# A change to a kernel

A Trainium2 kernel in Tile for eight cores. Each change is traced through the code before it is run; then its result is given, and at the end why.

## The inputs

From the reference program:

~~~python
D_MODEL = 1024
BATCH = 1
SEQ = 512
DEPTH = 2
CHUNK = 64
Q_BLOCK = 128
D_MIX = D_MODEL
MLA_HEADS = 8
QK_NOPE = 64
QK_ROPE = 32
V_DIM = 64
Q_LORA = 256
KV_LORA = 128
ROPE_THETA = 10000.0
SGU_GROUPS = 4
SGU_GROUP_DIM = 64
SGU_WIDTH = SGU_GROUPS * SGU_GROUP_DIM
SGU_BLOCK = 128
LRU_HEADS = 4
LRU_HEAD_DIM = 64
LRU_WIDTH = LRU_HEADS * LRU_HEAD_DIM
CONV_W = 4
LRU_C = 8.0
D_IN = Q_LORA + KV_LORA + QK_ROPE + 2 * SGU_WIDTH + 2 * LRU_WIDTH
IN_SPLITS = (Q_LORA,
             Q_LORA + KV_LORA,
             Q_LORA + KV_LORA + QK_ROPE,
             Q_LORA + KV_LORA + QK_ROPE + SGU_WIDTH,
             Q_LORA + KV_LORA + QK_ROPE + 2 * SGU_WIDTH,
             Q_LORA + KV_LORA + QK_ROPE + 2 * SGU_WIDTH + LRU_WIDTH)
D_FF = 2816
N_EXPERTS = 8
TOP_K = 2
D_FF_EXPERT = 1408
N_DENSE = (DEPTH + 1) // 2
N_MOE = DEPTH // 2
NEG_INF = -1e30
kernel_name = "hybrid_mla_sgu_rglru_moe_trunk"
~~~

The reference program's inputs, by name, type and shape, before any split over the cores:

~~~text
x: bfloat16 [1, 512, 1024]
c: bfloat16 [1, 1024]
w_mod: bfloat16 [2, 1024, 6144]
b_mod: bfloat16 [2, 6144]
pre_mix_g: bfloat16 [2, 1024]
post_mix_g: bfloat16 [2, 1024]
w_in: bfloat16 [2, 1024, 1440]
q_norm_g: bfloat16 [2, 256]
w_uq: bfloat16 [2, 256, 768]
kv_norm_g: bfloat16 [2, 128]
w_ukv: bfloat16 [2, 128, 1024]
sgu_ln_g: bfloat16 [2, 256]
sgu_ln_b: bfloat16 [2, 256]
sgu_w: bfloat16 [2, 4, 128, 128]
sgu_b: bfloat16 [2, 4, 128]
conv_w: bfloat16 [2, 4, 256]
conv_b: bfloat16 [2, 256]
lru_wa: bfloat16 [2, 4, 64, 64]
lru_ba: bfloat16 [2, 256]
lru_wx: bfloat16 [2, 4, 64, 64]
lru_bx: bfloat16 [2, 256]
lru_lambda: bfloat16 [2, 256]
w_o: bfloat16 [2, 1024, 1024]
pre_ffn_g: bfloat16 [2, 1024]
post_ffn_g: bfloat16 [2, 1024]
ffn_w_gate: bfloat16 [1, 1024, 2816]
ffn_w_up: bfloat16 [1, 1024, 2816]
ffn_w_down: bfloat16 [1, 2816, 1024]
moe_router: bfloat16 [1, 1024, 8]
moe_w_gate: bfloat16 [1, 8, 1024, 1408]
moe_w_up: bfloat16 [1, 8, 1024, 1408]
moe_w_down: bfloat16 [1, 8, 1408, 1024]
~~~

## The kernel

This version passes the check below. Parts that the changes do not touch are left out, as marked.

~~~python
import ml_dtypes
import numpy as np
import concourse.bass as bass
import concourse.tile as tile
from concourse import mybir
dt = mybir.dt
AF = mybir.ActivationFunctionType
OP = mybir.AluOpType
AX = mybir.AxisListType
F32, F16, B16, F32R = dt.float32, dt.float16, dt.bfloat16, dt.float32r
ALL = ("core_a", "core_b", "hbm")
PAIR = ("core_a", "core_b")
GROUPS = [list(range(8))]
HV = ((0, 4), (4, 8))
DEP = mybir.DependencyInfo(mybir.DependencyClass.Sync, mybir.DependencyReason.DATA)
T = 64
NEG = -1e30
CAPS = (224, 256, 320, 512)
# ... lines 19 to 48 left out
def _tables():
    pos = np.arange(512, dtype=np.float32)
    inv = (10000.0 ** (-np.arange(0, 32, 2, dtype=np.float32) / 32)).astype(np.float32)
    ang = (inv[:, None] * pos[None, :]).astype(np.float32)
# ... lines 53 to 58 left out
    for r in range(8):
        half = r % 2
        base = 64 * (r - half)
        for s in range(128):
            tok = base + s
            R, rem = tok // 64, tok % 64
            core[r, s, (rem % 4) * 128 + 16 * R + rem // 4] = 1.0
# ... lines 66 to 69 left out
        core[r, :, 672:800] = np.triu(np.ones((128, 128), np.float32), 1)
# ... lines 71 to 79 left out
def kernel(tc, ins, outs):
    nc = tc.nc
    V, S, P, TE, SY = nc.vector, nc.scalar, nc.gpsimd, nc.tensor, nc.sync
# ... lines 83 to 93 left out
    ):
        def ps(bank, shape, dtype=F32):
            return PS.tile(shape, dtype, name=f"b{bank}", tag=f"b{bank}")
        def exchange(dst, src, **kw):
            with tc.collective(replica_groups=GROUPS, shared_outs=[dst], sems=1) as cc:
                (sem,) = cc.sems
                inc = cc.remote_dma_broadcast_einops(dst, src, remote_sem=sem, **kw)
                cc.wait_inc(sem, inc, acquire=[dst])
        def exchange2(pairs, kw=None, **one):
            kw = kw or one
            with tc.collective(replica_groups=GROUPS, shared_outs=[d for d, _ in pairs], sems=len(pairs)) as cc:
                kws = [kw] * len(pairs) if isinstance(kw, dict) else kw
                incs = [cc.remote_dma_broadcast_einops(d, v, remote_sem=sem, **w) for (d, v), sem, w in zip(pairs, cc.sems, kws)]
                for (d, _), sem, inc in zip(pairs, cc.sems, incs):
                    cc.wait_inc(sem, inc, acquire=[d])
        def warm(n):
            pw = ps(7, [128, 512])
            for i in range(n):
                TE.matmul(pw[:], ones16[:], wrow[:], start=True, stop=True)
        def ld(out_, in_, after=None, eng=None):
            i = (eng or SY).dma_start(out=out_, in_=in_)
            if after is not None:
# ... lines 116 to 118 left out
        def bulk(out_, in_, after):
            i = ld(out_, in_, after)
            if len(flow) >= 4:
                tc.add_manual_dep(i.ins, flow[-4].ins.name, DEP, reason="few bulk loads in flight")
            flow.append(i)
        regions = []
        def ordered(on):
            if on:
                regions.append(tc.manual_schedule())
# ... lines 128 to 132 left out
        rows = C.tile([96, 128], B16, name="rows")
        xin = A.tile([64, 1024], B16, name="xin")
        idb = C.tile([128, 128], B16, name="idb")
        id16 = C.tile([128, 128], F16, name="id16")
        wmod = []
        w_in, w_o, w_os = [], [], []
        def load_wmod(l, after=None):
            wmod.append(W.tile([128, 8, 768], B16, name=f"wmod{l}", tag="wmod"))
            v = ins["w_mod"][l].rearrange("(k p) n -> p k n", p=128)
            if after is None:
# ... lines 143 to 147 left out
        def load_win(l, after=None, parts=None):
            if len(w_in) <= l:
                w_in.append(W.tile([128, 8, 1440], B16, name=f"w_in{l}", tag="w_in"))
# ... lines 151 to 157 left out
        def load_wo(l, after=None):
            w_o.append(W.tile([96, 8, 1024], B16, name=f"w_o{l}", tag="w_o"))
            w_os.append(W.tile([128, 2, 1024], B16, name=f"w_os{l}", tag="w_os"))
            v = ins["w_o"][l]
# ... lines 162 to 164 left out
            for k in range(2):
                bulk(w_os[l][:, k, :], vs[:, k, :], after)
            for k in range(0, 8, 2):
                bulk(w_o[l][0:64, k:k + 2, :], va[:, k:k + 2, :], after)
            for k in range(0, 8, 4):
                bulk(w_o[l][64:96, k:k + 4, :], vb[:, k:k + 4, :], after)
# ... lines 171 to 173 left out
        for i, n in enumerate(("pre_mix_g", "post_mix_g", "pre_ffn_g", "post_ffn_g")):
            ld(rows[20 + 16 * i:36 + 16 * i, :], ins[n].rearrange("l (k p) -> (l k) p", p=128), eng=S)
        rowsb = C.tile([16, 128], B16, name="rowsb")
        V.memset(rowsb[:], 0.0)
        ld(rowsb[0:8, 0:64], ins["conv_w"].rearrange("l t c -> (l t) c"), eng=P)
        ld(rowsb[8:10, 0:64], ins["conv_b"][:, :], eng=P)
        for i, n in enumerate(("lru_ba", "lru_bx", "lru_lambda")):
            ld(rowsb[10 + 2 * i:12 + 2 * i, :].rearrange("l (c i) -> l c i", c=4),
               ins[n][:, :].unsqueeze(1).to_broadcast([2, 4, 32]), eng=P)
        ld(rows[84:88, :], ins["q_norm_g"].rearrange("l (k p) -> (l k) p", p=128), eng=P)
        ld(rows[88:90, :], ins["kv_norm_g"][:, :], eng=P)
# ... lines 185 to 191 left out
        coret = C.tile([128, 1040], F16, name="coret")
        ropek, fold, ropeq, id32 = widet[0:64, 0:64], widet[0:64, 64:192], widet[:, 192:704], widet[:, 704:832]
        tri = coret[:, 672:800]
        ones = C.tile([128, 128], B16, name="ones")
        V.memset(ones[:], 1.0)
        wrow = C.tile([128, 512], F16, name="wrow")
        P.iota(wrow[:], [[1, 512]], base=1, channel_multiplier=0, allow_small_or_imprecise_dtypes=True)
        ones16 = C.tile([128, 128], F16, name="ones16")
        V.memset(ones16[:], 1.0)
        onesr = C.tile([128, 2, 128], F32R, name="onesr")
        V.tensor_scalar_mul(onesr[:, 0, :], ones[:], 1.0 / 256)
        V.tensor_scalar_mul(onesr[:, 1, :], ones[:], 1.0 / 128)
        mrow = C.tile([1, 128], B16, name="mrow")
# ... lines 205 to 214 left out
        wuq_b = C.tile([128, 2, 2, 96], B16, name="wuq_b")
        wukv_b = C.tile([128, 2, 128], B16, name="wukv_b")
        wsr = C.tile([64, 2, 4, 128], B16, name="wsr")
        sgb = C.tile([1, 2, 4, 64], B16, name="sgb")
        lng = C.tile([64, 2, 256], B16, name="lng")
        lnb = C.tile([64, 2, 256], B16, name="lnb")
        wcat = C.tile([64, 2, 96], B16, name="wcat")
        router_b = C.tile([128, 8, 8], B16, name="router_b")
        fg = W.tile([128, 8, 352], B16, name="fg")
        fu = W.tile([128, 8, 352], B16, name="fu")
        fd = W.tile([128, 3, 1024], B16, name="fd")
# ... lines 226 to 231 left out
        def load_early(after):
            ld(wcat[:, :, 0:32], ins["lru_wa"].rearrange("l a i j -> i (l a) j"), after)
            ld(wcat[:, :, 32:64], ins["lru_wx"].rearrange("l a i j -> i (l a) j"), after)
            ld(coret[:], c_core[bass.ds(pid, 1), :, :].rearrange("a p n -> (a p) n"), after)
# ... lines 236 to 247 left out
        def load_ffn(after):
# ... lines 249 to 252 left out
            for i, (o, n) in enumerate(FK):
                bulk(fd[0:n, i, :], ins["ffn_w_down"][0][o:o + n, :], after)
        def widen_up():
            for k in range(0, 8, 2):
                P.tensor_copy(fg32[:, k:k + 2, :], fg[:, k:k + 2, :])
            for k in range(0, 8, 2):
                P.tensor_copy(fu32[:, k:k + 2, :], fu[:, k:k + 2, :])
        def widen_down():
            for i, (o, n) in enumerate(FK):
                P.tensor_copy(fd32[0:n, i, :], fd[0:n, i, :])
        def load_moe_up(i, after):
            if not mgu:
                t = W.tile([128, 2, 8, 1408], B16, name="mgu", tag="mgu")
                mgu.extend([t[:, 0], t[:, 1]])
            v = ins[("moe_w_gate", "moe_w_up")[i]][0, 0].rearrange("(k p) n -> p k n", p=128)
            for k in range(8):
                for a in (0, 704):
                    bulk(mgu[i][:, k, a:a + 704], v[:, k, a:a + 704], after)
        def load_moe_down(after):
            md.append(W.tile([128, 11, 1024], B16, name="md", tag="w_in"))
            v = ins["moe_w_down"][0, 0].rearrange("(k p) n -> p k n", p=128)
            for k in range(11):
                bulk(md[0][:, k, :], v[:, k, :], after)
        pr = ps(1, [128, 96], B16)
        TE.transpose(pr[:, 0:20], rows[0:20, :], idb[0:20, 0:20])
        ccol = C.tile([128, 8], F32, name="ccol")
        V.tensor_copy(ccol[:], pr[:, 0:8])
        bmod = C.tile([128, 12], F32, name="bmod")
        V.tensor_copy(bmod[:], pr[:, 8:20])
        th = C.tile([128, 8], F32, name="th")
        S.activation(th[:], ccol[:], AF.Tanh, scale=0.5)
        xT = A.tile([128, 8, T], F32, name="xT")
        px = ps(4, [128, 8, T], B16)
        for k in range(8):
            TE.transpose(px[:, k, :], xin[:, 128 * k:128 * k + 128], idb[0:64, 0:64])
        V.tensor_copy(xT[:], px[:])
        cond = C.tile([128, 8], F32, name="cond")
        V.scalar_tensor_tensor(cond[:], th[:], 1.0, ccol[:], op0=OP.add, op1=OP.mult)
        V.tensor_scalar_mul(cond[:], cond[:], 0.5)
# ... lines 292 to 303 stand in the diff
        gcol = C.tile([128, 96], F32, name="gcol")
        def gains():
# ... lines 306 to 313 stand in the diff
            msum = C.tile([128, 6], F32, name=f"msum{l}")
            V.tensor_reduce(msum[:], pm[:], axis=AX.X, op=OP.add)
            got = V.tensor_tensor(msum[:], msum[:], bmod[:, 6 * l:6 * l + 6], op=OP.add)
            if l == 0:
# ... lines 318 to 323 stand in the diff
            for n, j, g in (("Am", 1, 20), ("Gm", 2, 36), ("Af", 4, 52), ("Gf", 5, 68)):
                v = C.tile([128, 8], F32, name=f"{n}{l}")
                gs = gcol[:, g + 8 * l:g + 8 * l + 8]
                ms = mall[:, 8 * j:8 * j + 8]
                if n[0] == "A":
                    V.scalar_tensor_tensor(v[:], ms, 1.0, gs, op0=OP.add, op1=OP.mult)
                else:
                    got = V.tensor_tensor(v[:], ms, gs, op=OP.mult)
                d[n] = v
            if l == 0:
                load_mid(got)
            d["shm"] = mall[:, 0:8]
            d["shf"] = mall[:, 24:32]
            MOD.append(d)
        modulation(0)
        prb = ps(3, [128, 16], B16)
        TE.transpose(prb[:], rowsb[:], idb[0:16, 0:16])
        gb = C.tile([128, 16], F32, name="gb")
        V.tensor_copy(gb[:], prb[:])
        spl = C.tile([128, 2], F32, name="spl")
        p2sp = C.tile([128, 2], F32, name="p2sp")
        S.activation(spl[:], gb[:, 14:16], AF.Softplus, scale=-1.0)
        V.tensor_scalar_mul(p2sp[:], spl[:], 2.0)
        m4sp = C.tile([128, 2], F32, name="m4sp")
        V.tensor_scalar_mul(m4sp[:], spl[:], -4.0)
        wuq = C.tile([128, 2, 2, 128], F32, name="wuq")
        wukv = C.tile([128, 2, 128], F32, name="wukv")
        wkr = C.tile([128, 2, 8, 64], B16, name="wkr")
        qg = C.tile([128, 2, 3], F32, name="qg")
        sgT = C.tile([128, 2, 4, 4, T], F16, name="sgT")
        Gt = C.tile([64, 2, 4, 96], F16, name="Gt")
        cb16 = C.tile([64, 2], B16, name="cb16")
        bl = C.tile([128, 2, 3], F32, name="bl")
        router = C.tile([128, 8, 8], F32, name="router")
        V.tensor_scalar_mul(qg[:, :, 0:2], gcol[:, 84:88].rearrange("p (l k) -> p l k", l=2), float(96 ** -0.5))
        V.tensor_copy(qg[:, :, 2], gcol[:, 88:90])
        def prep_a(l):
            P.tensor_copy(wuq[:, l, :, 0:96], wuq_b[:, l, :, :])
            P.tensor_copy(wuq[:, l, :, 96:112], wuq_b[:, l, :, 80:96])
            P.tensor_copy(wuq[:, l, :, 112:128], wuq_b[:, l, :, 64:80])
            P.tensor_copy(wukv[:, l, :], wukv_b[:, l, :])
        wms, wts, pjs = {}, {}, {}
        def prep_pool(l):
            P.tensor_copy(wcat[:, l, 64:96], coret[0:64, 640:672])
            wms[l] = A.tile([64, 4, 128], F16, name="wm")
            P.tensor_tensor(wms[l][:], wsr[:, l, :, :], coret[0:64, 512:640].unsqueeze(1).to_broadcast([64, 4, 128]), op=OP.mult)
        def prep_gt(l):
            for tap in range(4):
                V.tensor_scalar_mul(Gt[:, l, tap, :], wcat[:, l, :], gb[0:64, 4 * l + tap:4 * l + tap + 1])
            V.tensor_copy(cb16[:, l:l + 1], gb[0:64, 8 + l:9 + l])
        def prep_turn(l):
            pw = ps(4, [128, 4, T], F16)
            for g in range(4):
                TE.transpose(pw[:, g, :], wms[l][:, g, :], id16[0:64, 0:64])
            wts[l] = A.tile([128, 4, T], F16, name="wt")
            V.tensor_copy(wts[l][:], pw[:])
        def prep_order(l):
            pjs[l] = [ps(4 + j, [128, 4, T]) for j in range(4)]
            for j in range(4):
                TE.matmul(pjs[l][j][:], coret[:, 128 * j:128 * j + 128], wts[l][:], start=True, stop=True)
            pb = ps(0, [128, 3])
            for c in range(4):
                for q in range(3):
                    TE.matmul(pb[32 * c:32 * c + 32, q:q + 1], wcat[:, l, 32 * q:32 * q + 32], cb16[:, l:l + 1], start=True, stop=True)
            V.tensor_tensor(bl[:, l, 0:2], pb[:, 0:2], gb[:, 10 + l:14 + l:2], op=OP.add)
            V.tensor_scalar_mul(bl[:, l, 0:2], bl[:, l, 0:2], 0.5)
            V.tensor_copy(bl[:, l, 2:3], pb[:, 2:3])
        def prep_keep(l):
            for j in range(4):
                S.copy(sgT[:, l, j, :, :], pjs[l][j][:])
        def prep_win(l):
            P.tensor_copy(wkr[:, l, :, 0:32], w_in[l][:, :, 384:416])
            P.tensor_copy(wkr[:, l, :, 32:48], w_in[l][:, :, 400:416])
            P.tensor_copy(wkr[:, l, :, 48:64], w_in[l][:, :, 384:400])
        def bc(col, n=T):
# ... lines 399 to 431 stand in the diff
        thr = C.tile([1, len(CAPS) - 1], F32, name="thr")
        for i, n in enumerate(CAPS[:-1]):
            V.memset(thr[:, i:i + 1], float(n))
        h32 = A.tile([128, 8, T], F32, name="h32")
        hh = A.tile([128, 8, T], F16, name="hh")
        hl = A.tile([128, 8, T], F16, name="hl")
        def phase(name):
            return tc.sbuf_pool(name=name, bufs=1, reuse_waits="tile")
# ... lines 440 to 452 stand in the diff
                for i, hx in enumerate((hh, hl)):
                    for k in range(8):
                        lhs = wi[:, k, 128 * m:128 * m + 128] if m < 3 else wkr[:, l, k, :]
                        TE.matmul(pl[0:n, m, :], lhs, hx[:, k, :], start=(i == 0 and k == 0), stop=(i == 1 and k == 7))
            po = ps(3, [128, 6, T])
            def branch(*ms, po=po):
                for m in ms:
                    c0 = (416, 544, 928, 1056, 1184, 1312)[m]
                    for i, hx in enumerate((hh, hl)):
                        for k in range(8):
                            TE.matmul(po[:, m, :], wi[:, k, c0:c0 + 128], hx[:, k, :], start=(i == 0 and k == 0), stop=(i == 1 and k == 7))
            branch(2)
            lat = A.tile([128, 4, T], F32, name="lat")
            sq = A.tile([128, 3, T], F32R, name="sql")
            S.activation(sq[:], pl[:, 0:3, :], AF.Square)
            krm = A.tile([64, T], F32, name="krm")
            V.tensor_tensor(krm[:], pl[0:64, 3, :], ropek[:], op=OP.mult)
            lg3 = A.tile([128, 3, T], F32, name="lg3")
            V.tensor_tensor(lg3[:], pl[:, 0:3, :], bc(qg[:, l, :]), op=OP.mult)
            ss = ps(0, [128, 3, T])
            TE.matmul(ss[:, 0, :], onesr[:, 0, :], sq[:, 0, :], start=True, stop=False)
            TE.matmul(ss[:, 0, :], onesr[:, 0, :], sq[:, 1, :], start=False, stop=True)
            TE.matmul(ss[:, 1, :], onesr[:, 1, :], sq[:, 2, :], start=True, stop=True)
            TE.matmul(ss[:, 2, :], fold[:], krm[:], start=True, stop=True)
            rs = A.tile([128, 2, T], F32, name="rsl")
            S.activation(rs[:], ss[:, 0:2, :], AF.Abs_reciprocal_sqrt, bias=eps6[:])
            V.tensor_copy(lat[:, 3, :], ss[:, 2, :])
            V.tensor_tensor(lat[:, 0:2, :], lg3[:, 0:2, :], bt(rs[:, 0, :], 2), op=OP.mult)
            last = V.tensor_tensor(lat[:, 2, :], lg3[:, 2, :], rs[:, 1, :], op=OP.mult)
            prep_turn(l)
            LAT = A.tile([128, 4, 8, T], F32, name="LAT")
            exchange(LAT[:], lat[:], repeat="R p s t -> S p s R t")
            if l == 0:
                load_small(last)
            loads(last)
# ... lines 488 to 491 left out
            zs = A.tile([96, 8, T], F16, name="zs")
            for m in range(2):
                for hf in range(2):
                    o = 4 * m + 2 * hf
                    S.copy(zs[0:64, o:o + 2, :], po[64 * hf:64 * hf + 64, 2 + m, :].unsqueeze(1).to_broadcast([64, 2, T]))
# ... lines 497 to 501 left out
            ZR = A.tile([96, 516], F16, name="ZR")
            V.memset(ZR[:, 0:4], 0.0)
            exchange(ZR[:, 4:516].rearrange("p (r t) -> p r t", r=8), zs[:], rearrange="R p S t -> S p R t")
# ... lines 505 to 507 left out
            for i, hx in enumerate((hh, hl)):
# ... lines 509 to 520 left out
            P.tensor_tensor(vs[:], mv[:, 1:2], eps5[0:64, :], op=OP.add)
            P.tensor_tensor(vs[:], vs[:], mhalf[0:64, :], op=OP.pow)
            ys = A.tile([96, 8, T], F16, name="ys")
# ... lines 524 to 528 left out
            V.tensor_tensor(qT[64:128, :], pq[64:128, :], ropeq[64:128, :], op=OP.mult)
            V.tensor_scalar(gv[:], gv[:], mv[:, 0:1], vs[:], op0=OP.subtract, op1=OP.mult)
            V.tensor_tensor(gv[:], gv[:], lng[:, l, :], op=OP.mult)
            v16 = A.tile([64, 256], F16, name="v16")
            V.tensor_tensor(v16[:], gv[:], lnb[:, l, :], op=OP.add)
            VR = A.tile([128, 4, 256], F16, name="VR")
            exchange(VR[:], v16[:], repeat="R (p j) f -> S (R p) j f", sizes={"p": 16})
# ... lines 536 to 546 left out
            zy4 = A.tile([128, 128], F16, name="zy4")
            for c in range(4):
                P.tensor_copy(zy4[32 * c:32 * c + 32, :], ZR[64:96, 4 + 128 * c:132 + 128 * c])
# ... lines 550 to 561 left out
            vv = A.tile([128, 4, 64], F16, name="vv")
            V.tensor_copy(vv[:], pvv[:])
            pes = [A.tile([128, 512], F16, name=f"pe{t}") for t in range(4)]
            sms = [A.tile([128, 1], F32, name=f"sm{t}") for t in range(4)]
            dgs = [A.tile([128, 128], F16, name=f"dg{t}") for t in range(4)]
            pts = [A.tile([128, t + 1, 128], F16, name=f"ptb{t}") for t in range(4)]
            scs = {}
            def scores(t):
# ... lines 570 to 572 left out
                TE.matmul(sc[:, n - 64:n], mrow[:], ones[0:1, 0:64], start=False, stop=True, skip_group_check=True)
# ... lines 574 to 581 left out
            def probs(t, eng):
# ... lines 583 to 585 left out
                (S.copy if eng is S else V.tensor_copy)(pts[t][:, 0:t + 1, :], pt[:, 0:t + 1, :])
# ... lines 587 to 594 left out
            V.scalar_tensor_tensor(xo[:], ti[:], 1.0, tw[:], op0=OP.add, op1=OP.mult)
            V.scalar_tensor_tensor(xo[:], pz[:, 2, :], bl[:, l, 2:3], xo[:], op0=OP.add, op1=OP.mult)
            V.tensor_tensor(xo[:], xo[:], rq[:], op=OP.mult)
# ... lines 598 to 600 left out
            V.scalar_tensor_tensor(xo[:], la[:], 1.0, xo[:], op0=OP.add, op1=OP.mult)
            hs = A.tile([128, 128], F32, name="hs")
            V.tensor_tensor_scan(hs[:], la[:], xo[:], 0.0, op0=OP.mult, op1=OP.add)
# ... lines 604 to 607 left out
            V.tensor_tensor_scan(ap[:], la[:], zer[:], 1.0, op0=OP.mult, op1=OP.add)
            soft(0)
            probs(3, S)
            scale(2)
            scale(1)
            probs(2, V)
            cr = A.tile([128, 1], F32, name="cr")
            V.memset(cr[0:32, :], 0.0)
            for c in range(3):
                o = slice(32 * c, 32 * c + 32)
                V.scalar_tensor_tensor(cr[32 * c + 32:32 * c + 64, :], ap[o, 127:128], cr[o, :], hs[o, 127:128], op0=OP.mult, op1=OP.add)
                if c == 0:
                    scale(0)
            probs(1, S)
            probs(0, V)
            for t in (3, 2, 1, 0):
                values(t)
            soon = A.tile([128, 1], F32, name="arsq")
            S.activation(soon[:], eps6[:], AF.Abs_reciprocal_sqrt)
            V.scalar_tensor_tensor(hs[:], ap[:], cr[:], hs[:], op0=OP.mult, op1=OP.add)
            for c in range(4):
                o = slice(32 * c, 32 * c + 32)
                V.tensor_tensor(ys[64:96, 2 * c:2 * c + 2, :], hs[o, :].rearrange("p (s t) -> p s t", s=2), zy4[o, :].rearrange("p (s t) -> p s t", s=2), op=OP.mult)
            YR = A.tile([96, 8, T], F16, name="YR")
            exchange(YR[:], ys[:], rearrange="R p S t -> S p R t")
            if l == 0:
                widen_down()
                prep_pool(1)
            else:
                P.tensor_copy(router[:], router_b[:])
            pg = ps(4, [128, 2, T])
            for g in range(4):
                o = pg[64 * (g % 2):64 * (g % 2) + 64, g // 2, :]
                for j in range(4):
                    TE.matmul(o, VR[:, j, 64 * g:64 * g + 64], sgT[:, l, j, g, :], start=(j == 0), stop=False)
                TE.matmul(o, ones[0:1, 0:64], sgb[:, l, g, :], start=False, stop=True)
# ... lines 644 to 690 stand in the diff
                if q == 0:
                    load_wo(1, mm)
                    prep_win(1)
            sendt = sends(A, "send")
            for hf in range(2):
                pds = [ps((7, 1, 2, 3)[m], [128, 512]) for m in range(4)]
                for ks in ((0, 1), (2,)):
                    for m in range(4):
                        for i in ks:
                            n = FK[i][1]
                            TE.matmul(pds[m][:], fd32[0:n, i, 512 * hf + 128 * m:512 * hf + 128 * m + 128], act[0:n, i, :], start=(i == 0), stop=(i == 2))
                for m in range(4):
                    dst = sendt[hf][:, :, m, :]
                    src = pds[m][:].rearrange("p (s t) -> p s t", s=8)
                    if m % 2:
# ... lines 706 to 712 stand in the diff
            for k in range(4):
                TE.transpose(pt[:, 128 * k:128 * k + 128], xT[:, 4 * hf + k, :], id32)
# ... lines 715 to 721 stand in the diff
                S.copy(hh[:, a:b, :], h32[:, a:b, :])
            plg = ps(1, [64, 8])
            for k in range(8):
                TE.matmul(plg[:], h32[:, k, :], router[:, k, :], start=(k == 0), stop=(k == 7))
            lg = A.tile([64, 8], F32, name="lg")
            V.tensor_copy(lg[:], plg[:])
            mx = A.tile([64, 8], F32, name="mx")
            V.max(mx[:], lg[:])
            mi = A.tile([64, 8], dt.uint32, name="mi")
            V.max_index(mi[:], mx[:], lg[:])
            mf = A.tile([64, 2], F32, name="mf")
            V.tensor_copy(mf[:], mi[:, 0:2])
            df = A.tile([64, 1], F32, name="df")
            V.tensor_tensor(df[:], mx[:, 1:2], mx[:, 0:1], op=OP.subtract)
            ge = A.tile([64, 1], F32, name="ge")
            S.activation(ge[:], df[:], AF.Exp)
# ... lines 738 to 743 stand in the diff
            V.tensor_scalar_add(g1[:, 0:1], ge[:], 1.0)
            V.reciprocal(g1[:, 0:1], g1[:, 0:1])
            V.tensor_tensor(g1[:, 1:2], g1[:, 0:1], ge[:], op=OP.mult)
            cm = A.tile([64, 2, 8], F32, name="cm")
            for i in range(2):
                V.tensor_scalar(cm[:, i, :], i8[:], mf[:, i:i + 1], g1[:, i:i + 1], op0=OP.is_equal, op1=OP.mult)
# ... lines 750 to 767 stand in the diff
            V.tensor_scalar(hit[:], thr[:], cnt[:], None, op0=OP.is_lt)
# ... lines 769 to 778 stand in the diff
            sgt = A.tile([128, 3, 8, 16, 4], F16, name="sgt")
            ye = A.tile([128, 3, 1024], F16, name="ye")
# ... lines 781 to 796 stand in the diff
                        V.tensor_copy(hs[:, m, first:cap], ph[:, 0:n0])
                for b, (o, n) in enumerate(blocks):
                    pg = ps(0, [128, 4])
                    pst = ps(1, [128, 4, 128], F16)
                    for j in range(4):
                        TE.transpose(pst[0:n, j, :], sel[:, j, o:o + n], id16[:])
                    V.tensor_copy(sgt[0:n, b, :, :, :].rearrange("n r p j -> n (r p) j"), pst[0:n].rearrange("n j q -> n q j"))
                    for j in range(4):
                        TE.matmul(pg[0:n, b:b + 1], sel[:, j, o:o + n], cg16[:, j:j + 1], start=(j == 0), stop=(j == 3))
                    V.tensor_copy(gs[0:n, b:b + 1], pg[0:n, b:b + 1])
                for i in range(11):
                    pgt = ps(2 + 2 * (i % 3), [128, 512])
                    pup = ps(3 + 2 * (i % 3), [128, 512])
                    for w, pq in ((mgu[0], pgt), (mgu[1], pup)):
                        for k in range(8):
                            TE.matmul(pq[:, 0:n0], w[:, k, 128 * i:128 * i + 128], hs[:, k, first:cap], start=(k == 0), stop=(k == 7))
                    sg = sgp[:, i % 2, 0:n0]
                    S.activation(sg, pgt[:, 0:n0], AF.Silu)
                    V.tensor_tensor(act[:, i, 0:n0], sg, pup[:, 0:n0], op=OP.mult)
                for b, (o, n) in enumerate(blocks):
                    for hf in range(2):
                        pd = ps(hf, [128, 512])
                        for i in range(11):
                            TE.matmul(pd[0:n, :], act[:, i, o - first:o - first + n], md[0][:, i, 512 * hf:512 * hf + 512], start=(i == 0), stop=(i == 10))
                        if hf:
                            S.activation(ye[0:n, b, 512:1024], pd[0:n, :], AF.Copy, scale=gs[0:n, b:b + 1])
                        else:
                            V.tensor_scalar_mul(ye[0:n, b, 0:512], pd[0:n, :], gs[0:n, b:b + 1])
                for m in range(8):
                    pd = ps((7, 6, 2, 3)[m % 4], [128, 512])
                    for b, (o, n) in enumerate(blocks):
                        TE.matmul(pd[:], ye[0:n, b, 128 * m:128 * m + 128], sgt[0:n, b, :, :, :].rearrange("n r p j -> n (r p j)"), start=(b == 0), stop=(b == len(blocks) - 1))
                    dst = sendt[m // 4][:, :, m % 4, :]
                    src = pd[:].rearrange("p (s t) -> p s t", s=8)
                    if first:
                        V.tensor_tensor(dst, dst, src, op=OP.add)
                    elif m % 2:
                        S.copy(dst, src)
# ... lines 835 to 840 stand in the diff
            reduce_back(A, "big1", sendt, d["Gf"], done=result)
        prep_win(0)
        prep_pool(0)
        def loads0(i):
            load_ffn(i)
            load_wo(0, i)
            load_wmod(1, i)
        def loads1(i):
            load_moe_up(1, i)
            load_moe_down(i)
        with phase("mix0") as pool:
            mixer(0, pool, loads0)
        with phase("ffn") as pool:
            dense_ffn(pool)
        with phase("mix1") as pool:
            mixer(1, pool, loads1)
        with phase("moe") as pool:
            moe(pool)
        with phase("res") as pool:
            XO = [pool.tile([128, 4, 512], B16, name=f"XO{hf}") for hf in range(2)]
            exchange2([(XO[hf][:], xo[:, 512 * hf:512 * hf + 512]) for hf in range(2)], repeat="R (p j) f -> S (R p) j f", sizes={"p": 16})
            ov = out.rearrange("a (q j) f -> (a q) j f", j=4)
            for hf in range(2):
                SY.dma_start(out=ov[:, :, 512 * hf:512 * hf + 512], in_=XO[hf][:])
        ordered(False)
~~~

## The check

Each version is built for the chip and then run in the instruction-level simulator with its race detector on. The run must end, and the outputs must be finite and agree with the reference within bounds. A version can fail by a data race, a semaphore race, a deadlock, NaN or inf, wrong values, a read of memory that it has not written, or a refusal by the build. The simulator fills memory that was never written with NaN and refuses most reads of bytes that still belong to an earlier tile. Tile gives a tile its slot at its first write; tiles of one tag take their slots in the order in which the code first writes them, while other ready work may be reordered; a deadlock over slots is found when the kernel is built.

## Change 1, to the kernel above

~~~diff
--- before.py
+++ after.py
@@ -292,12 +292,14 @@
         c2 = C.tile([128, 8, 2], F16, name="c2")
         V.tensor_copy(c2[:, :, 0], cond[:])
         V.tensor_tensor(c2[:, :, 1], cond[:], c2[:, :, 0], op=OP.subtract)
-        sqm = A.tile([128, 8, T], B16, name="sqm")
+        sqm = A.tile([128, 8, T], B16, name="sqm", tag="yg")
         for a, b in HV:
             S.activation(sqm[:, a:b, :], xT[:, a:b, :], AF.Square)
         ssm = ps(0, [128, T])
         for i in range(8):
             TE.matmul(ssm[:], ones[:], sqm[:, i, :], start=(i == 0), stop=(i == 7))
+        sxx = A.tile([128, T], F32, name="sxx")
+        V.tensor_copy(sxx[:], ssm[:])
         rsm0 = A.tile([128, T], F32, name="rsm0")
         S.activation(rsm0[:], ssm[:], AF.Abs_reciprocal_sqrt, scale=1.0 / 1024, bias=eps6[:])
         MOD = []
@@ -306,8 +308,8 @@
             pr2 = ps(2, [128, 96], B16)
             TE.transpose(pr2[:, 0:90], rows[0:90, :], idb[0:90, 0:90])
             V.tensor_copy(gcol[:, 0:90], pr2[:, 0:90])
-        def modulation(l):
-            pm = ps(5, [128, 6, 2])
+        def modulation(l, between=None):
+            pm = ps(0 if l else 5, [128, 6, 2])
             for i in range(6):
                 for k in range(8):
                     TE.matmul(pm[:, i, :], wmod[l][:, k, 128 * i:128 * i + 128], c2[:, k, :], start=(k == 0), stop=(k == 7))
@@ -318,6 +320,8 @@
                 load_early(got)
             if l == 0:
                 gains()
+            if between:
+                between()
             mall = C.tile([128, 48], F32, name=f"mall{l}")
             exchange(mall[:].rearrange("p (r i) -> p r i", r=8), msum[:], repeat="R p i -> S p R i")
             d = {}
@@ -399,33 +403,81 @@
             return col.unsqueeze(2).to_broadcast([col.shape[0], col.shape[1], n])
         def bt(row, k=8):
             return row.unsqueeze(1).to_broadcast([row.shape[0], k, row.shape[1]])
-        def rstd_of(src, tag):
+        def sum_sq(y2, tag):
             sq = A.tile([128, 8, T], B16, name="sq" + tag)
-            ss = ps(0, [128, T])
-            for a, b in HV:
-                S.activation(sq[:, a:b, :], src[:, a:b, :], AF.Square)
+            for i, (a, b) in enumerate(HV):
+                S.activation(sq[:, a:b, :], y2[i], AF.Square)
+            return sq
+        def total(bank, weights, sq):
+            ss = ps(bank, [128, T])
             for i in range(8):
-                TE.matmul(ss[:], ones[:], sq[:, i, :], start=(i == 0), stop=(i == 7))
+                TE.matmul(ss[:], weights[:, i, :] if weights is not None else ones[:], sq[:, i, :], start=(i == 0), stop=(i == 7))
+            return ss
+        def rstd(ss, tag):
             rs = A.tile([128, T], F32, name="rs" + tag)
             S.activation(rs[:], ss[:], AF.Abs_reciprocal_sqrt, scale=1.0 / 1024, bias=eps6[:])
             return rs
-        def residual(yps, G, done=None):
-            rs = rstd_of(yps, "r")
+        def residual(y2, G, done):
+            rs = rstd(total(0, None, sum_sq(y2, "r")), "r")
             warm(4)
             yg = A.tile([128, 8, T], F32, name="yg")
-            V.tensor_tensor(yg[:], yps, bc(G[:]), op=OP.mult)
+            for i, (a, b) in enumerate(HV):
+                V.tensor_tensor(yg[:, a:b, :], y2[i], bc(G[:, a:b]), op=OP.mult)
             for a, b in HV:
                 V.tensor_tensor(yg[:, a:b, :], yg[:, a:b, :], bt(rs[:], 4), op=OP.mult)
                 V.tensor_tensor(xT[:, a:b, :], xT[:, a:b, :], yg[:, a:b, :], op=OP.add)
-                if done:
-                    done(a // 4)
-        def modnorm(Acol, sh, h32, rs=None):
-            rs = rs or rstd_of(xT[:], "m")
+                done(a // 4)
+        def modnorm(Acol, sh, dst, rs):
             xr = A.tile([128, 8, T], F32, name="xr")
             V.tensor_tensor(xr[:], xT[:], bc(Acol[:]), op=OP.mult)
             for a, b in HV:
                 V.tensor_tensor(xr[:, a:b, :], xr[:, a:b, :], bt(rs[:], 4), op=OP.mult)
-                V.tensor_tensor(h32[:, a:b, :], xr[:, a:b, :], bc(sh[:, a:b]), op=OP.add)
+                V.tensor_tensor(dst[:, a:b, :], xr[:, a:b, :], bc(sh[:, a:b]), op=OP.add)
+        def premix(pool, G, Acol, tags=("xg", "g2b")):
+            xa = h32
+            xg = pool.tile([128, 8, T], F32, name="xg", tag=tags[0])
+            ga = pool.tile([128, 8], F32, name="ga")
+            g2 = pool.tile([128, 8], F32, name="g2")
+            g2b = pool.tile([128, 8, 128], B16, name="g2b", tag=tags[1])
+            V.tensor_tensor(g2[:], G[:], G[:], op=OP.mult)
+            V.tensor_tensor(ga[:], G[:], Acol[:], op=OP.mult)
+            V.tensor_tensor(xg[:], xT[:], bc(G[:]), op=OP.mult)
+            V.tensor_tensor(xa[:], xT[:], bc(Acol[:]), op=OP.mult)
+            P.tensor_copy(g2b[:], bc(g2[:], 128))
+            return xa, xg, ga, g2b
+        def advance(pool, y2, pre, G, tag="xgy"):
+            xa, xg, ga, g2b = pre
+            sq = sum_sq(y2, "r")
+            yg = A.tile([128, 8, T], F32, name="yg")
+            pr = pool.tile([128, 8, T], B16, name="xgy", tag=tag)
+            for i, (a, b) in enumerate(HV):
+                V.tensor_tensor(yg[:, a:b, :], y2[i], bc(ga[:, a:b]), op=OP.mult)
+                V.tensor_tensor(pr[:, a:b, :], y2[i], xg[:, a:b, :], op=OP.mult)
+            rs = rstd(total(0, None, sq), "r")
+            sgg = total(1, g2b, sq)
+            sxy = total(2, None, pr)
+            for a, b in HV:
+                V.tensor_tensor(yg[:, a:b, :], yg[:, a:b, :], bt(rs[:], 4), op=OP.mult)
+            v = A.tile([128, T], F32, name="sv")
+            V.tensor_tensor(v[:], sgg[:], rs[:], op=OP.mult)
+            V.scalar_tensor_tensor(v[:], sxy[:], 2.0, v[:], op0=OP.mult, op1=OP.add)
+            V.tensor_tensor(v[:], v[:], rs[:], op=OP.mult)
+            V.tensor_tensor(sxx[:], v[:], sxx[:], op=OP.add)
+            rs2 = rstd(sxx, "m")
+            warm(6)
+            V.tensor_tensor(yg[:], yg[:], xa[:], op=OP.add)
+            def norm(sh, dst):
+                for a, b in HV:
+                    V.tensor_tensor(yg[:, a:b, :], yg[:, a:b, :], bt(rs2[:], 4), op=OP.mult)
+                    V.tensor_tensor(dst[:, a:b, :], yg[:, a:b, :], bc(sh[:, a:b]), op=OP.add)
+            def update():
+                t = A.tile([128, 8, T], F32, name="xr")
+                for i, (a, b) in enumerate(HV):
+                    V.tensor_tensor(t[:, a:b, :], y2[i], bc(G[:, a:b]), op=OP.mult)
+                V.tensor_tensor(t[:], t[:], bt(rs[:]), op=OP.mult)
+                V.tensor_tensor(xT[:], xT[:], t[:], op=OP.add)
+            return norm, update
+        state = []
         it = wrow
         i8 = C.tile([64, 8], F32, name="i8")
         P.iota(i8[:], [[1, 8]], base=0, channel_multiplier=0, allow_small_or_imprecise_dtypes=True)
@@ -440,13 +492,16 @@
         def mixer(l, A, loads):
             d = MOD[l]
             wi = w_in[l]
-            modnorm(d["Am"], d["shm"], h32, None if l else rsm0)
             if l:
-                warm(8)
+                state[-1][0](d["shm"], h32)
+            else:
+                modnorm(d["Am"], d["shm"], h32, rsm0)
             for a, b in HV:
                 S.copy(hh[:, a:b, :], h32[:, a:b, :])
                 V.tensor_tensor(hl[:, a:b, :], h32[:, a:b, :], hh[:, a:b, :], op=OP.subtract)
             prep_gt(l)
+            if l:
+                state[-1][1]()
             pl = ps(1, [128, 4, T])
             for m in range(4):
                 n = 128 if m < 3 else 64
@@ -644,47 +699,53 @@
             yu = A.tile([128, 2, T], F16, name="yu")
             for i in range(2):
                 V.tensor_tensor(yu[:, i, :], gu[:, i, :], pg[:, i, :], op=OP.mult)
-            pout = ps(3, [128, 8, T])
+            pre = premix(A, d["Gm"], d["Af"])
+            y2 = [ps(3, [128, 4, T]), ps(5, [128, 4, T])]
             for m in range(8):
+                pout = y2[m // 4]
                 for k in range(2):
-                    TE.matmul(pout[:, m, :], w_os[l][:, k, 128 * m:128 * m + 128], yu[:, k, :], start=(k == 0), stop=False)
+                    TE.matmul(pout[:, m % 4, :], w_os[l][:, k, 128 * m:128 * m + 128], yu[:, k, :], start=(k == 0), stop=False)
                 for r in range(8):
-                    mm = TE.matmul(pout[:, m, :], w_o[l][:, r, 128 * m:128 * m + 128], YR[:, r, :], start=False, stop=(r == 7))
+                    mm = TE.matmul(pout[:, m % 4, :], w_o[l][:, r, 128 * m:128 * m + 128], YR[:, r, :], start=False, stop=(r == 7))
                 if m == 0 and l == 0:
                     load_win(1, mm)
-            residual(pout[:], d["Gm"])
+            state.append(advance(A, [y[:] for y in y2], pre, d["Gm"]))
         def sends(A, tag):
             t = A.tile([128, 2, 8, 4, T], F16, name="send", tag=tag)
             return [t[:, 0], t[:, 1]]
-        def reduce_back(A, tag, sendt, G, loads=None, done=None):
+        def reduce_back(A, tag, sendt, G, loads=None, pre=None, done=None):
             soon = A.tile([128, 1], F32, name="soon")
             S.activation(soon[:], eps6[:], AF.Abs_reciprocal_sqrt)
             rt = A.tile([128, 2, 8, 4, T], F16, name="recv", tag=tag)
             recvt = [rt[:, 0], rt[:, 1]]
-            pf = ps(4, [128, 8, T])
+            pf = [ps(4, [128, 4, T]), ps(5, [128, 4, T])]
             exchange2([(recvt[i], sendt[i]) for i in range(2)], rearrange="R (a f) S k t -> S (R f) a k t", sizes={"f": 16})
             for i in range(2):
                 for a in range(8):
-                    mm = TE.matmul(pf[:, 4 * i:4 * i + 4, :], coret[:, 912 - 16 * a:1040 - 16 * a], recvt[i][:, a, :, :], start=(a == 0), stop=(a == 7))
+                    mm = TE.matmul(pf[i][:], coret[:, 912 - 16 * a:1040 - 16 * a], recvt[i][:, a, :, :], start=(a == 0), stop=(a == 7))
             if loads:
                 loads(mm)
-            residual(pf[:], G, done)
+            if done:
+                residual([y[:] for y in pf], G, done)
+            else:
+                state.append(advance(A, [y[:] for y in pf], pre, G, "hr"))
         def dense_ffn(A):
             d = MOD[0]
             hr = A.tile([128, 8, T], F32R, name="hr")
-            modnorm(d["Af"], d["shf"], hr)
-            HT = [A.tile([128, 8, 4, T], F32R, name=f"HT{q}") for q in range(2)]
-            exchange2([(HT[q][:], hr[:, a:b, :]) for q, (a, b) in enumerate(HV)], repeat="R p k t -> S p R k t")
-            modulation(1)
-            warm(16)
+            state[-1][0](d["shf"], hr)
+            KS = ((0, 2), (2, 4), (4, 8))
+            HT = [A.tile([128, 8, b - a, T], F32R, name=f"HT{q}") for q, (a, b) in enumerate(KS)]
+            exchange2([(HT[q][:], hr[:, a:b, :]) for q, (a, b) in enumerate(KS)], repeat="R p k t -> S p R k t")
+            modulation(1, state[-1][1])
+            warm(5)
             act = A.tile([128, 3, 512], F32R, name="act0")
             pgu = [(ps(1 + 2 * i, [128, 512]), ps(2 + 2 * i, [128, 512])) for i in range(3)]
-            for q, (a, b) in enumerate(HV):
+            for q, (a, b) in enumerate(KS):
                 for i, (o, n) in enumerate(FK):
                     for w, pp in zip((fg32, fu32), pgu[i]):
                         for k in range(a, b):
                             mm = TE.matmul(pp[0:n, :], w[:, k, o:o + n], HT[q][:, :, k - a, :], start=(k == 0), stop=(k == 7))
-                    if q:
+                    if q == 2:
                         sg = A.tile([128, 512], F32, name=f"sg{i % 2}")
                         S.activation(sg[0:n, :], pgu[i][0][0:n, :], AF.Silu)
                         V.tensor_tensor(act[0:n, i, :], sg[0:n, :], pgu[i][1][0:n, :], op=OP.mult)
@@ -706,7 +767,8 @@
                         S.copy(dst, src)
                     else:
                         V.tensor_copy(dst, src)
-            reduce_back(A, "recv", sendt, d["Gf"], lambda i: load_moe_up(0, i))
+            pre = premix(A, d["Gf"], MOD[1]["Am"], ("HT2", "HT1"))
+            reduce_back(A, "recv", sendt, d["Gf"], lambda i: load_moe_up(0, i), pre)
         xo = A.tile([64, 1024], B16, name="xout", tag="xin")
         def result(hf):
             pt = ps(1 + hf, [64, 512])
@@ -715,7 +777,7 @@
             S.copy(xo[:, 512 * hf:512 * hf + 512], pt[:])
         def moe(A):
             d = MOD[1]
-            modnorm(d["Af"], d["shf"], h32)
+            state[-1][0](d["shf"], h32)
             early = A.tile([128, 1], F32, name="early")
             S.activation(early[:], eps6[:], AF.Exp)
             for a, b in HV:
@@ -738,6 +800,7 @@
             pht = ps(2, [64, 1024], F16)
             for k in range(8):
                 TE.transpose(pht[:, 128 * k:128 * k + 128], hh[:, k, :], id16[:])
+            warm(6)
             htok = A0.tile([64, 1024], F16, name="htok", tag="xin")
             S.copy(htok[:], pht[:])
             g1 = A.tile([64, 2], F32, name="g1")
@@ -750,18 +813,26 @@
             comb = A.tile([64, 8], F32, name="comb")
             V.tensor_tensor(comb[:], cm[:, 0, :], cm[:, 1, :], op=OP.add)
             cg = A.tile([128, 4], F32, name="cg")
-            HK = A.tile([128, 4, 1024], F16, name="HK", tag="big0")
-            exchange2([(cg[:], comb[:]), (HK[:], htok[:])],
-                      [dict(rearrange="R (p j) S -> S (R p) j", sizes={"p": 16}), dict(repeat="R (p j) f -> S (R p) j f", sizes={"p": 16})])
+            HK = [A.tile([128, 4, 512], F16, name=f"HK{hf}", tag=f"big0{hf}") for hf in range(2)]
+            exchange2([(cg[:], comb[:])] + [(HK[hf][:], htok[:, 512 * hf:512 * hf + 512]) for hf in range(2)],
+                      [dict(rearrange="R (p j) S -> S (R p) j", sizes={"p": 16})] + 2 * [dict(repeat="R (p j) f -> S (R p) j f", sizes={"p": 16})])
             m16 = A.tile([128, 4], F16, name="m16")
             V.tensor_scalar(m16[:], cg[:], 0.0, None, op0=OP.is_gt)
-            cg16 = A.tile([128, 4], F16, name="cg16")
-            V.tensor_copy(cg16[:], cg[:])
-            pp = ps(3, [128, 8])
+            pp = ps(0, [128, 8])
             TE.matmul(pp[:, 0:4], tri, m16[:], start=True, stop=True)
             for j in range(1, 4):
                 TE.matmul(pp[:, j:4], ones16[:], m16[:, 0:4 - j], start=False, stop=True, skip_group_check=True)
             TE.matmul(pp[0:1, 4:8], ones16[:, 0:1], m16[:], start=True, stop=True, skip_group_check=True)
+            pos = A.tile([128, 4], F32, name="pos")
+            V.scalar_tensor_tensor(pos[:], pp[:, 0:4], 1.0, m16[:], op0=OP.add, op1=OP.mult)
+            sel = A.tile([128, 4, 512], F16, name="sel", tag="sel")
+            for j in range(4):
+                V.tensor_scalar(sel[:, j, 0:CAPS[0]], it[:, 0:CAPS[0]], pos[:, j:j + 1], None, op0=OP.is_equal)
+            cg16 = A.tile([128, 4], F16, name="cg16")
+            V.tensor_copy(cg16[:], cg[:])
+            state[-1][1]()
+            for j in range(4):
+                V.tensor_scalar(sel[:, j, CAPS[0]:], it[:, CAPS[0]:], pos[:, j:j + 1], None, op0=OP.is_equal)
             cnt = A.tile([1, 1], F32, name="cnt")
             V.tensor_reduce(cnt[:], pp[0:1, 4:8], axis=AX.X, op=OP.add)
             hit = A.tile([1, len(CAPS) - 1], F32, name="hit")
@@ -769,10 +840,7 @@
             armi = A.tile([1, 1], dt.int32, name="armi")
             with nc.allow_low_precision("small integers"):
                 V.tensor_reduce(armi[:], hit[:], axis=AX.X, op=OP.add)
-            pos = A.tile([128, 4], F32, name="pos")
-            V.scalar_tensor_tensor(pos[:], pp[:, 0:4], 1.0, m16[:], op0=OP.add, op1=OP.mult)
-            warm(9)
-            sel = A.tile([128, 4, 512], F16, name="sel", tag="sel")
+            warm(2)
             hs = A.tile([128, 8, 512], F16, name="hsel", tag="big1")
             act = A.tile([128, 11, 288], F16, name="act1")
             sgp = A.tile([128, 2, 288], F32, name="sgp")
@@ -781,16 +849,13 @@
             gs = A.tile([128, 4], F32, name="gs")
             sendt = sends(A, "send")
             engs = [mybir.EngineType.PE, mybir.EngineType.Activation, mybir.EngineType.DVE]
-            for j in range(4):
-                V.tensor_scalar(sel[:, j, :], it[:], pos[:, j:j + 1], None, op0=OP.is_equal)
-            idx = nc.values_load(armi[0:1, 0:1], engines=engs, min_val=0, max_val=len(CAPS) - 1)
             def experts(first, cap):
                 n0 = cap - first
                 blocks = [(o, min(128, cap - o)) for o in range(first, cap, 128)]
                 for m in range(8):
-                    ph = ps(4 + m % 4, [128, 512])
+                    ph = ps((4, 6, 7, 2)[m % 4], [128, 512])
                     for j in range(4):
-                        TE.matmul(ph[:, 0:n0], HK[:, j, 128 * m:128 * m + 128], sel[:, j, first:cap], start=(j == 0), stop=(j == 3))
+                        TE.matmul(ph[:, 0:n0], HK[m // 4][:, j, 128 * (m % 4):128 * (m % 4) + 128], sel[:, j, first:cap], start=(j == 0), stop=(j == 3))
                     if m % 2:
                         S.copy(hs[:, m, first:cap], ph[:, 0:n0])
                     else:
@@ -835,6 +900,7 @@
                     else:
                         V.tensor_copy(dst, src)
             experts(0, CAPS[0])
+            idx = nc.values_load(armi[0:1, 0:1], engines=engs, min_val=0, max_val=len(CAPS) - 1)
             for arm in tc.Switch({e: idx for e in engs}, len(CAPS)):
                 if arm:
                     experts(CAPS[0], CAPS[arm])
~~~

### Trace

1. The diff in order.
   - Start: `sqm` takes tag `yg`; new `sxx` [128,64] F32, 256 B.
   - `modulation`: gains `between`; `pm` moves to bank 0 for l=1.
   - `rstd_of` splits into `sum_sq`, `total` and `rstd`; new `premix`, `advance` and list `state`.
   - `mixer` start: `norm`, then `update` after `prep_gt`.
   - `mixer` end: `pout` becomes banks 3 and 5; `premix`, `advance`.
   - `reduce_back`: `pf` becomes banks 4 and 5.
   - `dense_ffn`: three `KS` pieces; tags `HT2`, `HT1` and `hr` reused.
   - `moe`: `HK` split in two, `pp` to bank 0, `sel` built in two parts, `update` placed between them, `ph` banks (4,6,7,2), `values_load` after `experts(0, CAPS[0])`.

2. Does the algebra of `advance` match the old residual plus norm? The new x is x + rs·G·y. Its sum of squares is sxx + rs·(2·sum(xGy) + rs·sum(G²y²)). The code sets `v` = `sgg`·`rs`, then 2·`sxy` + `v`, then times `rs`, then adds `sxx`. These agree. `g2b[:, i, :]` holds g2[p,i] in all 128 columns, so each output row receives the full sum. The norm value is rs·y·(G·A) + x·A, then times `rs2`, plus `sh`: equal to the old result. The first `sxx` is the plain sum from `ssm`, and `rstd` applies 1/1024, so the scale is consistent.

3. Precision. The old code also squared into bf16 before summing 1024 terms. `pr` and `g2b` add roundings of about 2^-9 per element, averaged over the sum. No term cancels strongly, because the sum is dominated by positive squares. A router near-tie could flip, but only on an error the old code carried at similar size.

4. Operand rules. `V.tensor_tensor(v[:], sgg[:], rs[:])` has one PSUM input; `scalar_tensor_tensor(v[:], sxy[:], 2.0, v[:])` has one; `y2[i]` with `bc(...)` or `xg` has one. The Trainium skill's PSUM page warns that a VectorE instruction with two PSUM tensor inputs reads the second as zeros; no new line does that. `P.tensor_copy(g2b[:], bc(g2[:], 128))` is SBUF to SBUF, so GpSimd stays off PSUM. The matmuls of `total` pair bf16 with bf16, N = 64.

5. `update` reads `y2` late. Is a bank rewritten in between, in code order?
   - Mixer 0 holds banks 3 and 5. Following are totals in 0, 1, 2, `warm` in 7, then `pm` in 0, then `between()`. The `pgu` banks 1 to 6 come only after `modulation(1, state[-1][1])`. With `pm` still in bank 5 this would have been a slot cycle; `ps(0 if l else 5)` removes it.
   - FFN holds banks 4 and 5: totals 0, 1, 2, `warm` 7, then mixer 1's `norm`, `prep_gt` (no PSUM), `update`; `pl = ps(1...)` follows.
   - Mixer 1 holds 3 and 5: `plg` 1, `pht` 2, `warm` 7, `pp` 0, then `update`. The old `pp` bank 3 would have conflicted; it is 0 now. `experts` comes later.

6. Which `state` entry is met? Appends run mixer 0, FFN, mixer 1. `dense_ffn` takes entry 0, mixer 1 takes entry 1 (its own append is at its end), `moe` takes entry 2. `reduce_back` in `moe` has `done=result`, hence `residual` and no append. All indices match.

7. Do the closures keep tiles of a closed phase pool? `norm` uses `yg`, `rs2`; `update` uses `y2`, `G`, `rs`, `xT` and `t`. In `advance`, the parameter is named `pool`, so `A.tile` there means the outer pool. `xg`, `ga`, `g2b`, `pr` belong to the phase pool and are read only inside `advance`. No late read of a phase tile remains.

8. `xa = h32`. Mixer 0: `h32` is last read for `hh`, `hl`, then written by `premix`, read by `yg += xa`, before any `norm` writes it. In the FFN, `premix` runs after `modulation(1)`, so `xT` has been updated and `MOD[1]` exists. In mixer 1, `update` sits at the start, well before `premix`. The freshness of `xT` is therefore right at all three.

9. Tags.
   - `yg`: `sqm` (B16, 1 KiB) ends at the `ssm` matmuls; then each `yg` is consumed by its `norm` before the next `advance`.
   - `xr`: `modnorm` once, then `t` per update.
   - `HT2`: 8·4·64·4 = 8192 B, then `xg` 2048 B; `HT1`: 4096 B, then `g2b` 2048 B. Both are written after the gate and up matmuls in code, and those do not depend on them.
   - `hr`: 2048 B, then `xgy` 1024 B. Could the sending DMA still read `hr`? The DMA is a tracked accessor of `hr`, and `wait_inc` for all pieces precedes the matmuls that lead to `pr`. Local order comes from the tile's release on its accessors.
   
   No cycle over slots appears.

10. `KS` loop. q=0 covers k 0..1 with `start` at k=0; q=1 covers 2..3; q=2 covers 4..7 with `stop` at 7 and the Silu under `q == 2`. `HT[q][:, :, k - a, :]` indexes 0..1, 0..1, 0..3, giving N = 512. `if q == 0` still fires once. Total HT size stays 16 KiB. `exchange2` makes three semaphores, one per pair.

11. `moe` exchange: three pairs and 1 + 2 = 3 keyword dicts. `HK[m // 4][:, j, 128 * (m % 4):...]` covers m=0..3 in half 0 and 4..7 in half 1; m=7 ends at 512. Total size is the same 8 KiB.

12. `sel`: columns 0..223 are written before `update`, 224..511 after. `experts(0, 224)` reads blocks (0,128) and (128,96); later arms read from 224 up, at most 512. All are written first. `pos` reads `pp` after its matmuls, with `m16` already computed. `cg16` is ready before the gate matmuls.

13. `values_load` now follows `experts(0, ...)`. `armi` is written once earlier, its tag is not reused, and the switch comes after the load. Nothing in the first call uses `idx`.

14. Bank collisions: ScalarE squares `y2` while VectorE multiplies it, in the same bank. Tile serializes such same-bank pairs; the two halves in separate banks let PE write one while the other is read.

15. Space: the mixer phase grows by about 5 KiB plus small tiles, while `sqm` gives back 1 KiB. The total cannot be formed because many tiles are left out. Prior uses of bank 5 in the mixer are partly left out; printed readers all precede `y2`.

16. Weighing: no printed line gives a fault. The riskiest access is the deferred read of `y2` in `update`; it is closed by the code order of `between()` before `pgu`, and by `pm` and `pp` in bank 0. Remaining risk is unseen space and numeric closeness. The forecast is that it will pass.

Verdict before the run: it passes the check (chance of passing: 77 in 100).

### Result

The version passed the check.

## Why change 1 passed

A near version deadlocked:

~~~text
concourse.bass_interp.DeadlockException: Deadlock detected!
Tile b3_2143 (needed by I-2144, InstMatmult from kernel.py::822) is waiting for a slot of tag 'b3' (without tag= or offset=, a tile's tag is its name) of pool 'ps' (bufs=1); all of that tag's slots are held by b3_1933.
If the tiles on a line above must be live at the same time, raise bufs= for their tag or give some of them another tag.
Core 0, ins I-2145, InstMatmult from kernel.py::824 deadlocked waiting for instruction I-2144, InstMatmult from kernel.py::822 to start in instruction I-2145
[cut]
~~~

From that version to this one:

~~~diff
--- before.py
+++ after.py
@@ -819,5 +819,5 @@
             m16 = A.tile([128, 4], F16, name="m16")
             V.tensor_scalar(m16[:], cg[:], 0.0, None, op0=OP.is_gt)
-            pp = ps(3, [128, 8])
+            pp = ps(0, [128, 8])
             TE.matmul(pp[:, 0:4], tri, m16[:], start=True, stop=True)
             for j in range(1, 4):
@@ -850,10 +850,9 @@
             sendt = sends(A, "send")
             engs = [mybir.EngineType.PE, mybir.EngineType.Activation, mybir.EngineType.DVE]
-            idx = nc.values_load(armi[0:1, 0:1], engines=engs, min_val=0, max_val=len(CAPS) - 1)
             def experts(first, cap):
                 n0 = cap - first
                 blocks = [(o, min(128, cap - o)) for o in range(first, cap, 128)]
                 for m in range(8):
-                    ph = ps(4 + m % 4, [128, 512])
+                    ph = ps((4, 6, 7, 2)[m % 4], [128, 512])
                     for j in range(4):
                         TE.matmul(ph[:, 0:n0], HK[m // 4][:, j, 128 * (m % 4):128 * (m % 4) + 128], sel[:, j, first:cap], start=(j == 0), stop=(j == 3))
@@ -902,4 +901,5 @@
                         V.tensor_copy(dst, src)
             experts(0, CAPS[0])
+            idx = nc.values_load(armi[0:1, 0:1], engines=engs, min_val=0, max_val=len(CAPS) - 1)
             for arm in tc.Switch({e: idx for e in engs}, len(CAPS)):
                 if arm:
~~~

The riskiest point is the PSUM read that `update` defers. In mixer 1, `y2 = [ps(3, [128, 4, T]), ps(5, [128, 4, T])]` stays live until `state[-1][1]()` in `moe`. Each bank tag has one slot, so no tile that must finish before that call may ask for bank 3 or 5.

The line that keeps this right is `pp = ps(0, [128, 8])`. Bank 0's previous tile, the `total(0, None, sq)` sum, was read by `rstd` inside `advance`, so its slot comes free.

The near version wrote `pp = ps(3, [128, 8])`. Its message says the tile for a matmul, `b3_2143`, waits for tag `b3` (bufs=1), held by `b3_1933`. By the hunk's line numbers, line 822 is `TE.matmul(pp[:, 0:4], tri, m16[:], start=True, stop=True)`, so the waiting tile is `pp`; the last bank-3 tile written before it in the code is the first half of mixer 1's `y2`, the holder. The first half is released only after `update`, and `pos`, which reads `pp`, stands before `update` on the same engine. So `pp` waits for `update`, and the code order puts `update` behind `pp`'s reader. The message names the holder but, as far as it is printed, not this last link, which rests on VectorE keeping the code's order here.

The starting kernel also used bank 3 for `pp`. There `residual(pout[:], d["Gm"])` had consumed `pout` before `moe` began, so nothing held the slot. The one-slot rule comes from the message, and the order from the code.

On a chip. No chip run of this version is shown, and a pass in the simulator leaves that open.

The trace in hindsight. Step 5 decided it: it followed each held `y2` pair to its `update` and noted that "The old `pp` bank 3 would have conflicted; it is 0 now", which is the fault the near version shows.

The recounts hold: HT pieces 4096 + 4096 + 8192 = 16384 B, `HK` 2 × 4 × 512 × 2 = 8192 B, and mixer growth 2048 + 2048 + 1024 + 64 = 5184 B.

The pass settles the space doubt of step 15, and the numeric closeness of step 3 for the tested inputs. Step 15's remark on earlier bank 5 users rested on left-out lines, and step 3's claim about cancellation was a judgement.

To carry over. When a change defers the last read of a one-slot PSUM tile, list every tile of that bank tag requested before the deferred read, and check that none of them, nor its reader, must come before that read.
